# A change to a kernel

A Trainium2 kernel in Tile. Each change is traced through the code before it is run; then its result is given, and at the end why.

## The inputs

From the reference program:

~~~python
D_MODEL = 2048
BATCH = 1
SEQ = 256
DEPTH = 2
MEM_LEN = 256
RET_HEADS = 4
RET_WIDTH = D_MODEL // 4
RET_DV = RET_WIDTH // RET_HEADS
RET_DK = RET_DV
RET_CHUNK = 128
S5_WIDTH = D_MODEL // 4
S5_GROUP = 16
S5_GROUPS = S5_WIDTH // S5_GROUP
S5_STATE = 64
DIFF_WIDTH = D_MODEL // 2
DIFF_HEADS = 8
DIFF_DV = DIFF_WIDTH // DIFF_HEADS
DIFF_DQK = DIFF_DV // 2
Q_BLOCK = 128
REL_BUCKETS = 32
REL_MAX_DIST = 128
X_HEADS = 4
X_HEAD_DIM = 128
X_WIDTH = X_HEADS * X_HEAD_DIM
D_FF = 4 * D_MODEL
EPS = 1e-6
MIX_WIDTH = RET_WIDTH + S5_WIDTH + DIFF_WIDTH
RET_QK_W = RET_HEADS * RET_DK
DIFF_QK_W = DIFF_HEADS * 2 * DIFF_DQK
IN_SIZES = (RET_QK_W, RET_QK_W, RET_WIDTH, RET_WIDTH, S5_WIDTH, DIFF_QK_W, DIFF_QK_W, DIFF_WIDTH)
IN_WIDTH = int(sum(IN_SIZES))
IN_SPLITS = tuple(int(v) for v in np.cumsum(IN_SIZES)[:-1])
kernel_name = 'hybrid_ret_s5_diffattn_block'
~~~

The reference program's inputs, by name, type and shape:

~~~text
x: float32 [1, 256, 2048]
mem: float32 [1, 256, 2048]
positions: int32 [1, 256]
rel_bias: float32 [32, 8]
w_in: float32 [2, 2048, 5632]
w_out: float32 [2, 2048, 2048]
lam_re: float32 [2, 32, 64]
lam_im: float32 [2, 32, 64]
log_dt: float32 [2, 32]
b_re: float32 [2, 32, 64, 16]
b_im: float32 [2, 32, 64, 16]
c_re: float32 [2, 32, 16, 64]
c_im: float32 [2, 32, 16, 64]
d_skip: float32 [2, 512]
w_glu: float32 [2, 512, 512]
lam_q1: float32 [2, 64]
lam_k1: float32 [2, 64]
lam_q2: float32 [2, 64]
lam_k2: float32 [2, 64]
g_subln: float32 [2, 128]
w_xq: float32 [2, 2048, 512]
w_xkv: float32 [2, 2048, 1024]
w_xo: float32 [2, 512, 2048]
w_up: float32 [2, 2048, 8192]
w_down: float32 [2, 8192, 2048]
g_mix_pre: float32 [2, 2048]
g_mix_post: float32 [2, 2048]
g_mem: float32 [2, 2048]
g_x_pre: float32 [2, 2048]
g_x_post: float32 [2, 2048]
g_mlp_pre: float32 [2, 2048]
g_mlp_post: float32 [2, 2048]
~~~

## The kernel

This version passes the check below. Parts that the changes do not touch are left out, as marked.

~~~python
import math
from contextlib import ExitStack
import concourse.bass as bass
import concourse.tile as tile
from concourse import mybir
from concourse._compat import with_exitstack
F32 = mybir.dt.float32
F32R = mybir.dt.float32r
I32 = mybir.dt.int32
BF16 = mybir.dt.bfloat16
AF = mybir.ActivationFunctionType
ALU = mybir.AluOpType
# ... lines 13 to 15 left out
P = 128
D = 2048
S = 256
NK = D // P
L = 2
# ... lines 21 to 23 left out
DKW = 384
C_RQ, C_RK, C_RV, C_RG, C_DV = 0, 1, 2, 3, 4
G_SU, G_DQ, G_DK = 0, 2, 6
def inv_2pi_parts(n, bits=12):
    from fractions import Fraction
    pi = Fraction(31415926535897932384626433832795028841971693993751058209749445923, 10 ** 64)
    r = 1 / (2 * pi)
    out = []
    for _ in range(n):
        e = 0
        while r * Fraction(2) ** e < 2 ** (bits - 1):
# ... lines 35 to 37 left out
        out.append(float(part))
        r -= part
    return out
class Trunk:
    def __init__(self, ctx, tc, ins, out):
        self.ctx, self.tc, self.nc, self.i, self.out = ctx, tc, tc.nc, ins, out
        self.bg = []
# ... lines 45 to 50 stand in the diff
    def nm(self, s):
        self.uid += 1
        return f"{s}_{self.uid}"
    def pool(self, name, bufs=1, space=None, ctx=None, **kw):
        if space is not None:
            kw["space"] = space
        return (ctx or self.ctx).enter_context(self.tc.tile_pool(name=name, bufs=bufs, **kw))
    def sm(self, tag="sm"):
        return self.ps_sm.tile([P, 512], F32, tag="sm", name=self.nm("sm"))
    def tick(self, n=1):
        for _ in range(n):
            while self.bg:
                try:
                    next(self.bg[0])
                    break
                except StopIteration:
                    self.bg.pop(0)
            else:
                return
    def pause(self, n):
        for _ in range(n):
            yield
    def lanes(self, *gens):
        gens = list(gens)
        while gens:
            for g in list(gens):
                if next(g, 0) is not None:
                    gens.remove(g)
                else:
                    yield
    def drain(self, upto=None):
        while self.bg and (upto is None or upto in self.bg):
            self.tick()
    def consts(self):
# ... lines 85 to 95 stand in the diff
        nc.vector.tensor_scalar(m[:, 0:n], ss, scale, EPS, ALU.mult, ALU.add)
        nc.gpsimd.tensor_tensor(out=out, in0=m[:, 0:n], in1=self.mhalf[:, 0:n], op=ALU.pow)
    def square_sum(self, src, accum, n=512):
        j = self.tmp.tile([P, 512], BF16, tag="junk", name=self.nm("junk"), bufs=1)
        self.nc.scalar.activation(j[:, 0:n], src, AF.Square, accum_out=accum)
    def split_act(self, hi, lo, src):
        self.nc.scalar.copy(out=hi, in_=src)
        self.nc.vector.tensor_tensor(out=lo, in0=src, in1=hi.bitcast(F32), op=ALU.subtract)
    def plan(self):
# ... lines 105 to 111 stand in the diff
                for g in groups + [G_DQ + 2 * half, G_DQ + 2 * half + 1, G_DK + 2 * half, G_DK + 2 * half + 1]:
                    yield from chunk("w_inb", g, range(4))
                yield from chunk("w_ina", C_DV + half, range(8))
            for ks in (self.KO, self.KD):
                for c in range(2):
                    yield from chunk("w_out", c, ks)
# ... lines 118 to 130 left out
    def fetch(self):
        key = next(self.todo, None)
        if key is None:
            return
        src = self.i[key[0]]
        for k in key[1]:
# ... lines 137 to 148 stand in the diff
            n = len(self.have)
            self.fetch()
            if len(self.have) == n:
                break
        key, hi, lo = self.have.pop(0)
        assert key == (name, idx), (key, name, idx)
        return hi, lo
    def T8(self, slot, shape, dt=F32R, name="t"):
# ... lines 157 to 164 stand in the diff
            self.nc.vector.scalar_tensor_tensor(out=hT[j][:, q, 1, ts_], in0=src[:, q, :], scalar=g, in1=hi.bitcast(F32), op0=ALU.mult, op1=ALU.subtract)
# ... lines 166 to 174 stand in the diff
        ps = self.sm()
        for q in range(4):
            nc.tensor.transpose(ps[:, q * P:(q + 1) * P], src[:, q * P:(q + 1) * P], self.ident)
        ts_ = slice(t * P, (t + 1) * P)
        self.scale_split(hT, j, ts_, ps.rearrange("p (a b) -> p a b", a=4), gcol)
# ... lines 180 to 196 stand in the diff
        ss = self.tmp.tile([P, 4], F32, tag="tiny", name=self.nm("ss"), bufs=8)
        for j in range(4):
            self.square_sum(self.x[:, t, j * 512:(j + 1) * 512], ss[:, j:j + 1])
        return self.total_rstd(ss)
    def total_rstd(self, ss):
        tot = self.tmp.tile([P, 4], F32, tag="tiny", name=self.nm("tot"), bufs=8)
        self.nc.vector.tensor_reduce(out=tot[:, 0:1], in_=ss, axis=AX.X, op=ALU.add)
        r = self.tmp.tile([P, 1], F32, tag="rs", name=self.nm("rs"), bufs=8)
        self.rstd(r, tot[:, 0:1], 1.0 / D, 1)
        return r
    def mm_A(self, a, lhs, kp, w, t, first, last):
        hi, lo = w
        for kk in range(2):
            h = lhs(2 * kp + kk)
            xh, xl = h[:, 0, t * P:(t + 1) * P], h[:, 1, t * P:(t + 1) * P]
            self.nc.tensor.matmul(a, lhsT=xh, rhs=hi[:, kk, :], start=first and kk == 0, stop=False)
            self.nc.tensor.matmul(a, lhsT=xh, rhs=lo[:, kk, :], start=False, stop=False)
            self.nc.tensor.matmul(a, lhsT=xl, rhs=hi[:, kk, :], start=False, stop=last and kk == 1)
    def acc2(self):
        return self.ps_acc.tile([P, 2, 512], F32, tag="acc", name=self.nm("acc"))
    def proj_A(self, lhs, nk, wap, c, sink, arg=None, kps=None, lag=(0, 0)):
        acc = self.acc2()
        kps = kps or list(range(nk // 2))
        n = len(kps)
        ws = {}
        def do(t, p):
            if self.first is not None and p % 2 == 0 and next(self.first, 0) is not None:
                self.first = None
            if p not in ws:
                ws[p] = self.wpiece(*wap, c, kps[p])
            self.mm_A(acc[:, t, :], lhs, kps[p], ws[p], t, p == 0, p == n - 1)
        l0, l1 = lag
        order = []
        p1 = 0
        for p in range(n):
            order.append((0, p))
            behind = l0 if p < n // 2 else l1
            while p1 <= p - behind:
                order.append((1, p1))
                p1 += 1
        for t, p in order:
            do(t, p)
            if t == 0:
                self.tick(self.nt)
        if l1:
            sink(acc, arg, 0, 1)
        for p in range(p1, n):
            do(1, p)
        if l1:
# ... lines 246 to 251 stand in the diff
        ws = []
        for kp in range(nk // 4):
            w = self.wpiece(*wap, c, kp)
            if split:
                self.mm_Bt(acc, rhs, kp, w, 0, kp == 0, kp == nk // 4 - 1)
                ws.append(w)
            else:
                hi, lo = w
                if halves:
                    for t in range(2):
                        self.mm_Bh(acc[:, t, :], rhs, kp, hi, lo, slice(t * P, (t + 1) * P), kp == 0, kp == nk // 4 - 1)
                    self.tick(self.nt)
                    continue
                for kk in range(4):
                    k = 4 * kp + kk
                    h = rhs(k)
                    for t in range(2):
                        a, cs = acc[:, t, 0:S], slice(t * P, (t + 1) * P)
                        nc.tensor.matmul(a, lhsT=hi[:, kk, cs], rhs=h[:, 0, :], start=(k == 0), stop=False)
                        nc.tensor.matmul(a, lhsT=hi[:, kk, cs], rhs=h[:, 1, :], start=False, stop=False)
                        nc.tensor.matmul(a, lhsT=lo[:, kk, cs], rhs=h[:, 0, :], start=False, stop=(k == nk - 1))
            self.tick(self.nt)
        for kp, w in enumerate(ws):
            self.mm_Bt(acc, rhs, kp, w, 1, kp == 0, kp == nk // 4 - 1)
        if split or halves:
            lo = self.tmp.tile([P, 2, S], F32, tag="f512", name=self.nm("ul"), bufs=2)
            nc.scalar.copy(out=lo, in_=acc[:, :, S:2 * S])
            s = self.tmp.tile([P, 2, S], F32, tag="b512", name=self.nm("us"), bufs=2)
            nc.vector.tensor_tensor(out=s, in0=acc[:, :, 0:S], in1=lo, op=ALU.add)
# ... lines 281 to 283 left out
    def mm_Bh(self, a, rhs, kp, hi, lo, cs, first, last):
        nc = self.nc
        turned = cs.start > 0 and not first
        for wide in ((False, True) if turned else (True, False)):
            for kk in range(4):
                h = rhs(4 * kp + kk)
                if wide:
                    nc.tensor.matmul(a, lhsT=hi[:, kk, cs], rhs=h, start=first and kk == 0, stop=last and turned and kk == 3)
                else:
                    nc.tensor.matmul(a[:, 0:S], lhsT=lo[:, kk, cs], rhs=h[:, 0, :], start=False, stop=last and not turned and kk == 3)
    def mm_Bt(self, acc, rhs, kp, w, tt, first, last):
        nc = self.nc
        hi, lo = w
        for kk in range(4):
            h = rhs(4 * kp + kk)[:, :, tt * P:(tt + 1) * P]
            for t in range(2):
# ... lines 300 to 306 stand in the diff
        t, ah, al, acc, f = (wk(F32) for _ in range(5))
        ii = wk(I32)
        v.tensor_scalar(t, ang, 4097.0, None, ALU.mult)
        v.tensor_tensor(out=f, in0=t, in1=ang, op=ALU.subtract)
        v.tensor_tensor(out=ah, in0=t, in1=f, op=ALU.subtract)
        v.tensor_tensor(out=al, in0=ang, in1=ah, op=ALU.subtract)
        v.tensor_scalar(acc, al, c[3], None, ALU.mult)
        for a, cc in ((ah, c[4]), (al, c[2]), (ah, c[3])):
            v.scalar_tensor_tensor(out=acc, in0=a, scalar=cc, in1=acc, op0=ALU.mult, op1=ALU.add)
        for a, cc in ((al, c[1]), (ah, c[2]), (al, c[0]), (ah, c[1]), (ah, c[0])):
            v.tensor_scalar(ii, a, cc, None, ALU.mult)
            v.scalar_tensor_tensor(out=f, in0=a, scalar=cc, in1=ii, op0=ALU.mult, op1=ALU.subtract)
            v.tensor_tensor(out=acc, in0=acc, in1=f, op=ALU.add)
        v.tensor_copy(ii, acc)
        v.tensor_tensor(out=f, in0=acc, in1=ii, op=ALU.subtract)
        v.scalar_tensor_tensor(out=t, in0=f, scalar=0.5, in1=f, op0=ALU.is_gt, op1=ALU.subtract)
# ... lines 323 to 330 stand in the diff
        v.tensor_scalar(x, a, -87.0, 88.0, ALU.max, ALU.min)
        v.tensor_scalar(k, x, 1.4426950408889634, None, ALU.mult)
        v.scalar_tensor_tensor(out=r, in0=k, scalar=-0.693359375, in1=x, op0=ALU.mult, op1=ALU.add)
        v.scalar_tensor_tensor(out=r, in0=k, scalar=2.12194440e-4, in1=r, op0=ALU.mult, op1=ALU.add)
        cs = [1.0 / math.factorial(n) for n in range(10)]
        v.tensor_scalar(p, r, cs[9], None, ALU.mult)
        for n in range(8, 0, -1):
            v.scalar_tensor_tensor(out=p, in0=p, scalar=cs[n], in1=r, op0=ALU.add, op1=ALU.mult)
        v.tensor_scalar(k, k, 127.0, 8388608.0, ALU.add, ALU.mult)
        v.scalar_tensor_tensor(out=out, in0=p, scalar=1.0, in1=k.bitcast(F32), op0=ALU.add, op1=ALU.mult)
    def params(self):
        nc, i, cp = self.nc, self.i, self.cp
        v = nc.vector
        sc = self.T8(6, [P, 2048], F32, "par")
        used = [0]
        class Scratch:
            def tile(_, shape, dt, name=None):
                n = 1
                for s_ in shape[1:]:
                    n *= s_
                a = sc[:, used[0]:used[0] + n]
                used[0] += n
                if dt != F32:
                    a = a.bitcast(dt)
                if len(shape) > 2:
                    names = "abcd"[:len(shape) - 1]
                    a = a.rearrange(f"p ({' '.join(names)}) -> p {' '.join(names)}", **{names[k]: shape[k + 1] for k in range(len(names))})
                return a
        wp = Scratch()
        if True:
            pt = wp.tile([P, PT_N], F32)
# ... lines 362 to 367 stand in the diff
            dt_ = cp.tile([P, 2, 32], F32, name="tabd")
            self.tabd = dt_
            for r in range(2):
                v.tensor_tensor(out=dt_[:, r].rearrange("p (g h) -> p g h", g=4), in0=part("tab")[:, 8 * r:8 * r + 8].unsqueeze(1).to_broadcast([P, 4, 8]),
# ... lines 372 to 434 stand in the diff
            v.reciprocal(out=den, in_=den)
            v.tensor_scalar(nr, pr[:, 1, :], -1.0, None, ALU.add)
            ni = pi[:, 1, :]
            self.fz = cp.tile([P, 2, 32], F32, name="fz")
            v.tensor_tensor(out=t1, in0=nr, in1=lr, op=ALU.mult)
            v.tensor_tensor(out=t2, in0=ni, in1=li, op=ALU.mult)
            v.tensor_tensor(out=t1, in0=t1, in1=t2, op=ALU.add)
            v.tensor_tensor(out=self.fz[:, 0, :], in0=t1, in1=den, op=ALU.mult)
            v.tensor_tensor(out=t1, in0=ni, in1=lr, op=ALU.mult)
            v.tensor_tensor(out=t2, in0=nr, in1=li, op=ALU.mult)
            v.tensor_tensor(out=t1, in0=t1, in1=t2, op=ALU.subtract)
            v.tensor_tensor(out=self.fz[:, 1, :], in0=t1, in1=den, op=ALU.mult)
            self.lam = cp.tile([P, L], F32, name="lam")
            lv = part("lam").rearrange("p (a x) -> p a x", a=4)
            pr4 = self.tmp.tile([P, 2, L, 64], F32, tag="b512", name="lamp", bufs=2)
            for k in range(2):
                v.tensor_tensor(out=pr4[:, k].rearrange("p l d -> p (l d)"), in0=lv[:, 2 * k, :], in1=lv[:, 2 * k + 1, :], op=ALU.mult)
            sd = wp.tile([P, 2, L], F32, name="lams")
            v.tensor_reduce(out=sd, in_=pr4, axis=AX.X, op=ALU.add)
            ed = wp.tile([P, 2, L], F32, name="lame")
            nc.scalar.activation(ed, sd, AF.Exp)
            v.tensor_tensor(out=self.lam, in0=ed[:, 0, :], in1=ed[:, 1, :], op=ALU.subtract)
            for l in range(L):
                v.tensor_scalar(self.lam[:, l:l + 1], self.lam[:, l:l + 1], 0.8 - 0.6 * math.exp(-0.3 * l), -1.0, ALU.add, ALU.mult)
# ... lines 459 to 461 left out
    def s5_bufs(self, l):
        if l == 0:
            return [self.T8(4, [P, 2048], F32, "ws"), self.T8(5, [P, 2048], F32, "ws"), self.ws2]
        return [self.s5w.tile([P, 2048], F32, name=self.nm("ws")), self.s5w.tile([P, 2048], F32, name=self.nm("ws")), self.s5w.tile([P, 1664], F32, name=self.nm("ws"))]
    def s5_setup(self, l, gate=None):
        nc, i = self.nc, self.i
        v = nc.vector
        bufs = self.s5_bufs(l)
# ... lines 470 to 488 left out
        tb = take(0, 0, 2, 16, 64) if l else self.T8(6, [P, 2, 16, 64], F32, "rt")
# ... lines 490 to 604 left out
    def su_sink(self, acc, arg):
        dst, f = arg
# ... lines 607 to 618 left out
    def s5_main(self, l, st):
# ... lines 620 to 628 left out
        def parts(u):
# ... lines 630 to 667 left out
        def emit(u):
            _, _, toe, cou = parts(u)
# ... lines 670 to 677 left out
            t1 = p.tile([P, 128], F32, tag="gl", name=self.nm("gl"), bufs=2)
            nc.scalar.activation(t1, y, AF.Square)
            v.tensor_scalar(t1, t1, 0.044715, 1.0, ALU.mult, ALU.add)
            t2 = p.tile([P, 128], F32, tag="gl", name=self.nm("gl"), bufs=2)
# ... lines 682 to 695 left out
        wg = self.tp.tile([P, 2, 4, 256], F32, tag="KV", name=self.nm("wg"), bufs=1)
# ... lines 697 to 710 left out
        for c in range(2):
            raw = wg[:, c]
            hl = self.T8(4 + c, [P, 2, 4, 256], F32R, "gw")
            hi, lo = hl[:, 0], hl[:, 1]
# ... lines 715 to 731 left out
    def t5(self):
# ... lines 733 to 737 left out
        cp = self.cp
        th = self.misc[:, 1:2]
        posk, posq = self.ipk[:, 0:256], self.ipk[:, 320:322]
        tb = cp.tile([P, 3, 32], BF16, name="tabs")
# ... lines 742 to 747 left out
        kv = self.tp.tile([P, 2048], F32, tag="KV", name="t5b", bufs=1)
        d = kv[:, 0:DKW].bitcast(I32)
        blocks = ((0, 0, 128, 0), (1, 128, 256, 4096))
        for t, k0, w, _ in blocks:
            nc.gpsimd.tensor_tensor(out=d[:, k0:k0 + w], in0=posq[:, t:t + 1].to_broadcast([P, w]), in1=posk[:, 0:w], op=ALU.subtract)
        near = kv[:, 512:512 + DKW // 2].bitcast(BF16)
# ... lines 754 to 798 left out
        ps = self.sm()
        for q in range(4):
            nc.tensor.transpose(ps[:, q * P:(q + 1) * P], st[:, q * P:(q + 1) * P], self.ident)
        nc.scalar.copy(out=dst[:, :, t * P:(t + 1) * P], in_=ps.rearrange("p (a b) -> p a b", a=4))
    def diff_heads(self, l, srcs, yds):
# ... lines 804 to 808 left out
        def probs(hh):
            bias = p.tile([P, DKW], F32, tag="bias", name=self.nm("bias"), bufs=2)
            nc.gpsimd.dma_start(out=bias, in_=self.biasd[hh])
            e = es[hh] = p.tile([P, 2, DKW], F32, tag="e", name=self.nm("e"), bufs=2)
            nm = p.tile([P, 2, 2], F32, tag="nm", name=self.nm("nm"), bufs=3)
            sm = p.tile([P, 2, 2], F32, tag="smx", name=self.nm("smx"), bufs=3)
# ... lines 815 to 871 left out
    def rope(self, acc, dst, t0=0, t1=2):
        nc = self.nc
        outs = []
        v = nc.vector
        for t in range(2):
            a = self.tmp.tile([P, 8, 64], F32, tag="b512", name=self.nm("ra"), bufs=2)
            b = self.tmp.tile([P, 8, 64], F32, tag="b512", name=self.nm("rb"), bufs=2)
            src = acc[:, t, :].rearrange("p (a b) -> p a b", a=8)
# ... lines 880 to 892 left out
    def ret_heads(self, l, qT, kT, rv, rg, st):
# ... lines 894 to 906 left out
        def apply(h):
            pt = pts.pop(h)
            hs = slice(h * P, h * P + P)
# ... lines 910 to 919 left out
        for t in range(2):
# ... lines 921 to 926 left out
            for h in range(4):
                hs = slice(h * P, h * P + P)
                v.scalar_tensor_tensor(out=o[:, hs], in0=po[t][:, hs], scalar=r[:, h:h + 1], in1=rg[:, t, hs], op0=ALU.mult, op1=ALU.mult)
            yield
            ps = self.sm()
            for h in range(4):
                nc.tensor.transpose(ps[:, h * P:(h + 1) * P], o[:, h * P:(h + 1) * P], self.ident)
            ts_ = slice(t * P, (t + 1) * P)
            self.split_act(yr[:, :, 0, ts_], yr[:, :, 1, ts_], ps.rearrange("p (a b) -> p a b", a=4))
    def silu(self, acc, dst, t0=0, t1=2):
        nc = self.nc
# ... lines 938 to 944 stand in the diff
        c, = arg
        nc = self.nc
        for t in range(t0, t1):
            self.square_sum(acc[:, t, :], self.yss[:, t, c:c + 1])
        cs = slice(c * 512, (c + 1) * 512)
        nc.vector.tensor_tensor(out=self.y[:, t0:t1, cs], in0=acc[:, t0:t1, :], in1=self.gpost[:, cs].unsqueeze(1).to_broadcast([P, t1 - t0, 512]), op=ALU.mult)
    def begin_post(self, gname, l):
        self.y = self.yp.tile([P, 2, D], F32, tag="y", name=self.nm("y"))
        self.gpost = self.yp.tile([P, D], F32, tag="gp", name=self.nm("gp"))
        self.nc.sync.dma_start(out=self.gpost, in_=self.i[gname][l:l + 1, :].to_broadcast([P, D]))
        self.yss = self.tmp.tile([P, 2, 4], F32, tag="yss", name=self.nm("yss"), bufs=2)
    def residual(self, t, rfix=None):
        nc = self.nc
        v = nc.vector
        if rfix is None:
            r = self.total_rstd(self.yss[:, t, :])
        else:
            r2 = self.tmp.tile([P, 1], F32, tag="rs", name=self.nm("r2"), bufs=8)
            v.tensor_tensor(out=r2, in0=rfix, in1=rfix, op=ALU.mult)
            r4 = self.tmp.tile([P, 1], F32, tag="rs", name=self.nm("r4"), bufs=8)
            v.tensor_scalar(r4, r2, r2, 1.0 / D, ALU.mult, ALU.mult)
            tot = self.tmp.tile([P, 4], F32, tag="tiny", name=self.nm("tot"), bufs=8)
            v.tensor_reduce(out=tot[:, 0:1], in_=self.yss[:, t, :], axis=AX.X, op=ALU.add)
            r = self.tmp.tile([P, 1], F32, tag="rs", name=self.nm("rs"), bufs=8)
            self.rstd(r, tot[:, 0:1], r4, 1)
            v.tensor_tensor(out=r, in0=r, in1=r2, op=ALU.mult)
        for j in range(4):
            cs = slice(j * 512, (j + 1) * 512)
            v.scalar_tensor_tensor(out=self.x[:, t, cs], in0=self.y[:, t, cs], scalar=r, in1=self.x[:, t, cs], op0=ALU.mult, op1=ALU.add)
            yield j
    def residual_then_T(self, hT, gcol, rfix=None, late=False):
        rs = []
        for t in range(2):
            with self.tc.high_priority(offset=1000):
# ... lines 979 to 984 left out
        ss = self.tmp.tile([P, 4], F32, tag="tiny", name=self.nm("ss"), bufs=8)
# ... lines 986 to 992 left out
        ones = self.tmp.tile([P, 2, P], F32, tag="b512", name=self.nm("ones"), bufs=2)
        nc.vector.memset(ones[:, 0, :], 1.0)
        ps = self.sm()
# ... lines 996 to 998 left out
        nc.scalar.copy(out=dst, in_=ps[:, 0:S])
    def mem_stat(self):
        nc = self.nc
        self.rmem = self.cp.tile([P, 2], F32, name="rmem")
        for t in range(2):
            ss = self.tmp.tile([P, 4], F32, tag="tiny", name=self.nm("ss"), bufs=8)
            m = self.tp.tile([P, 2048], F32, tag="KV", name=self.nm("mem"), bufs=1)
            self.after(m[:, 0:1], self.rv0)
            nc.gpsimd.dma_start(out=m, in_=self.i["mem"][0, t * P:(t + 1) * P, :])
            yield
            for j in range(4):
                self.square_sum(m[:, j * 512:(j + 1) * 512], ss[:, j:j + 1])
            r = self.total_rstd(ss)
            nc.vector.tensor_copy(self.rmem[:, t:t + 1], r)
            yield
    def plain(self, acc, arg):
        dst, f = arg
        self.nc.scalar.copy(out=dst[:, f:f + 2, :], in_=acc)
    def scaled(self, acc, arg):
        dst, f, row = arg
# ... lines 1019 to 1062 left out
    def cross_out(self, soft, eTs, xyT):
# ... lines 1064 to 1066 left out
        for t in range(2):
# ... lines 1068 to 1077 left out
            ts_ = slice(t * P, (t + 1) * P)
            self.split_act(xyT[:, :, 0, ts_], xyT[:, :, 1, ts_], ps.rearrange("p (a b) -> p a b", a=4))
    def proj_xo(self, l, xyT):
        w = ("w_xo", l)
        lhs = lambda k: xyT[:, k]
        pair = {}
        cur = []
        for t, c in ((0, 0), (0, 1), (1, 0), (0, 2), (1, 1), (0, 3), (1, 2), (1, 3)):
# ... lines 1086 to 1097 left out
            cs = slice(c * 512, (c + 1) * 512)
# ... lines 1099 to 1106 left out
    def down_sink(self, acc, arg, t0, t1):
# ... lines 1108 to 1110 left out
        cs = slice(c * 512, (c + 1) * 512)
# ... lines 1112 to 1120 left out
    def mlp(self, l, hT, rm):
        i = self.i
        for sc in range(4):
            uts = []
            for g in range(8):
                if g % 2 == 0:
                    uts.append(self.T8(4 + g // 2, [P, 4, 2, S], F32R, "uT"))
                self.proj_B(lambda k: hT[k // 4][:, k % 4], NK, ("w_up", l), sc * 8 + g, self.up_sink, (uts[-1][:, 2 * (g % 2):2 * (g % 2) + 2],), split=(sc == 0 and g == 0), halves=True)
            if sc == 0 and not rm:
                for t in range(2):
                    r = self.cp.tile([P, 1], F32, tag="rm", name=self.nm("rm"), bufs=2)
                    self.nc.vector.tensor_copy(r, self.stat_of(t, uts[0]))
                    rm.append(r)
            if sc == 0 and l + 1 < L:
                self.bg.append(self.s5_setup(l + 1, uts[0]))
            for c in range(4):
                self.proj_A(lambda k: uts[k // 4][:, k % 4], 16, ("w_down", l, sc), c, self.down_sink, (sc, c),
                            lag=(0, self.LAG) if (sc, c) == (3, 3) else (0, 0))
    def layer(self, l, hT):
        nc, i = self.nc, self.i
        v = nc.vector
        hk = lambda k: hT[k // 4][:, k % 4]
        w, wb = ("w_ina", l), ("w_inb", l)
        tk = self.TICKS[l]
        self.ahead = self.AHEAD[0 if l == 0 else 1]
        self.rush = l == 0
        self.nt = tk[0]
        with ExitStack() as mx:
            self.mixp = self.pool("mix", ctx=mx, reuse_waits="tile")
            def new(tag):
                return self.mixp.tile([P, 4, S], F32, tag=tag, name=self.nm(tag), bufs=2)
            def vsink(acc, dst, t0, t1):
                for t in range(t0, t1):
                    nc.scalar.activation(dst[:, t, :], acc[:, t, :], AF.Copy, scale=self.r_x[t])
# ... lines 1155 to 1173 stand in the diff
                if self.par is not None:
# ... lines 1175 to 1183 stand in the diff
                self.bg.append(self.ret_heads(l, rq, rk, rvv, rg, st))
                self.nt = tk[2]
                suP = new("dv").rearrange("p f (j c) -> p f j c", j=4)
                for f in range(0, 4, 2):
                    self.proj_B(hk, NK, wb, G_SU + f // 2, self.su_sink, (suP, f))
                self.drain()
            self.nt = tk[3]
            self.rush = False
            self.ahead = self.AHEAD[2]
            with ExitStack() as s5:
# ... lines 1194 to 1196 left out
                self.bg.append(gen)
                if l == 0:
                    gen = self.bg[-1] = self.lanes(gen, self.t5())
                dq, dk, dv = new("dq"), new("dk"), new("dv")
                dvv = dv.rearrange("p (t x) c -> p t (x c)", t=2)
                self.proj_2B(hk, wb, G_DQ, dq)
                self.proj_2B(hk, wb, G_DK, dk)
                self.proj_A(hk, NK, w, C_DV, vsink, dvv)
                self.drain(gen)
            self.nt = tk[4]
            self.ahead = self.AHEAD[3]
            yd = [self.T8(4, [P, 4, 2, S], F32R, "yd"), self.T8(5, [P, 4, 2, S], F32R, "yd")]
            with ExitStack() as df:
                self.dfp = self.pool("df", ctx=df, reuse_waits="tile")
                srcs = [(dq, dk, dvv)]
                self.bg.append(self.diff_heads(l, srcs, yd))
                dq, dk, dv = new("dq"), new("dk"), new("dv")
                srcs.append((dq, dk, dv.rearrange("p (t x) c -> p t (x c)", t=2)))
                self.proj_2B(hk, wb, G_DQ + 2, dq)
                self.proj_2B(hk, wb, G_DK + 2, dk)
                self.proj_A(hk, NK, w, C_DV + 1, vsink, srcs[1][2])
# ... lines 1218 to 1228 left out
        with ExitStack() as cx:
# ... lines 1230 to 1242 left out
            kv = self.tp.tile([P, 2, 1024], F32, tag="KV", name=self.nm("kv"), bufs=1)
# ... lines 1244 to 1249 left out
            for f in range(0, 4, 2):
                self.proj_B(mk, NK, ("w_xk", l), f // 2, self.scaled, (self.kv, f, self.row))
            qT = self.xp.tile([P, 4, S], F32, name=self.nm("xq"))
            xk = lambda k: hx[k // 4][:, k % 4]
            for f in range(0, 4, 2):
                self.proj_B(xk, NK, ("w_xq", l), f // 2, self.plain, (qT, f))
            soft = self.cross_scores(l, qT, rx)
            self.begin_post("g_x_post", l)
            def xvsink(acc, *_):
                for t in range(2):
                    nc.scalar.activation(self.vx[:, t, :], acc[:, t, :], AF.Copy, scale=self.rmem[:, t:t + 1])
            self.proj_A(mk, NK, ("w_xv", l), 0, xvsink)
# ... lines 1262 to 1267 left out
        with ExitStack() as cx:
# ... lines 1269 to 1274 left out
            if l + 1 < L:
                hT = self.newT("hT", 0)
                self.r_x = self.residual_then_T(hT, (l + 1) * 16, rm)
                return hT
            for t in range(2):
                for j in self.residual(t, rm[t]):
# ... lines 1281 to 1291 stand in the diff
        self.cp = self.pool("cp")
        self.tp = self.pool("tp")
        self.wp = self.pool("wp")
        self.tmp = self.pool("tmp")
        self.dp = self.pool("dp", space=DRAM)
        self.ps_acc = self.pool("psacc", bufs=2, space=PSUM)
        self.ps_sm = self.pool("pssm", bufs=4, space=PSUM)
        self.x = self.cp.tile([P, 2, D], F32, name="x")
        self.row = self.cp.tile([P, S], F32, name="row")
# ... lines 1301 to 1312 stand in the diff
def kernel_body(ctx: ExitStack, tc: tile.TileContext, ins: dict, out: bass.AP):
    Trunk(ctx, tc, ins, out).run()
_INS = ['x', 'mem', 'positions', 'rel_bias', 'w_in', 'w_out', 'lam_re', 'lam_im', 'log_dt', 'b_re', 'b_im',
        'c_re', 'c_im', 'd_skip', 'w_glu', 'lam_q1', 'lam_k1', 'lam_q2', 'lam_k2', 'g_subln',
        'w_xq', 'w_xkv', 'w_xo', 'w_up', 'w_down', 'g_mix_pre', 'g_mix_post', 'g_mem',
# ... lines 1318 to 1325 left out
PK, PK_N = spans([("ident", 128), ("gT", 128), ("dsk", 32), ("misc", 8), ("gs", 256)])
PT, PT_N = spans([("inv", 64), ("lre", 32), ("lim", 32), ("ldt", 32), ("lam", 512), ("bdm", 32), ("tab", 16)])
IP_N = 322
def layouts(x):
# ... lines 1330 to 1343 left out
    out["w_ina"] = tile_a(np.concatenate([x["w_in"][:, :, 0:2048], x["w_in"][:, :, 4608:5632]], axis=2))
# ... lines 1345 to 1359 left out
    gT = np.concatenate([x[n].reshape(L * NK, P) for n in ("g_mix_pre", "g_x_pre", "g_mlp_pre", "g_mem")]).T
    dsk = np.tile(x["d_skip"].reshape(L * 16, 32).T, (4, 1))
    lo = [float(b) if b < 16 else float(math.ceil(16 * 8 ** ((b - 16) / 16) - 1e-9)) for b in range(32)]
    lo[0] = -3.0e38
    misc = np.zeros((P, 8), f)
    misc[:, 0] = math.pi / 2
    misc[:, 1] = np.tile(np.array(lo, f), 4)
# ... lines 1367 to 1391 left out
def kernel(**inputs):
# ... lines 1393 to 1398 left out
    arrays, args = {}, {}
    host = layouts({n: _np.asarray(inputs[n]) for n in _INS})
    for name, a in host.items():
        arrays[f"in_{name}_dram"] = a
        args[name] = nc.dram_tensor(f"in_{name}_dram", a.shape, _mybir.dt.from_np(a.dtype), kind="ExternalInput").ap()
# ... lines 1404 to 1409 left out
~~~

## The check

Each version is built for the chip and then run in the instruction-level simulator with its race detector on. The run must end, and the outputs must be finite and agree with the reference within bounds. A version can fail by a data race, a semaphore race, a deadlock, NaN or inf, wrong values, a read of memory that it has not written, or a refusal by the build. The simulator fills memory that was never written with NaN and refuses most reads of bytes that still belong to an earlier tile. Tile gives a tile its slot at its first write; tiles of one tag take their slots in the order in which the code first writes them, while other ready work may be reordered; a deadlock over slots is found when the kernel is built.

## Change 1, to the kernel above

~~~diff
--- before.py
+++ after.py
@@ -45,6 +45,7 @@
         self.first = None
         self.have = []
         self.rush = False
+        self.fresh = True
         self.todo = self.plan()
         self.uid = 0
         self.queue = 0
@@ -85,11 +86,21 @@
         nc, i = self.nc, self.i
         cp = self.cp
         pk = cp.tile([P, PK_N], F32, name="pk")
-        nc.sync.dma_start(out=pk, in_=i["pk"])
+        nc.sync.dma_start(out=pk[:, 0:PK["gT"][1]], in_=i["pk"][:, 0:PK["gT"][1]])
         self.ident, self.gT, self.dsk = (pk[:, PK[n][0]:PK[n][1]] for n in ("ident", "gT", "dsk"))
         self.misc, self.gs = pk[:, PK["misc"][0]:PK["misc"][1]], pk[:, PK["gs"][0]:PK["gs"][1]].rearrange("p (l e) -> p l e", l=L)
         self.mhalf = cp.tile([P, 4], F32, name="mhalf")
         nc.gpsimd.memset(self.mhalf, -0.5)
+        self.rest = (pk[:, PK["gT"][1]:PK_N], i["pk"][:, PK["gT"][1]:PK_N])
+    def warm_up(self):
+        nc = self.nc
+        z = self.tmp.tile([P, 512], BF16, tag="junk", name="warm", bufs=1)
+        nc.vector.memset(z, 0.0)
+        ps = self.sm()
+        for _ in range(self.WARM):
+            nc.tensor.matmul(ps, lhsT=z[:, 0:P], rhs=z, start=True, stop=True)
+        t = self.tmp.tile([P, 4], F32, tag="tiny", name=self.nm("warm"), bufs=8)
+        nc.scalar.copy(out=t, in_=self.mhalf)
     def rstd(self, out, ss, scale, n):
         nc = self.nc
         m = self.tmp.tile([P, 4], F32, tag="tiny", name=self.nm("ms"), bufs=8)
@@ -105,7 +116,9 @@
         for l in range(L):
             def chunk(n, c, kps, *pre):
                 return [(n, (l, *pre, c, k)) for k in kps]
-            for c in (C_RV, C_RG, C_RQ, C_RK):
+            for c, k in self.PAIR:
+                yield "w_ina", (l, (C_RV, C_RG)[c], k)
+            for c in (C_RQ, C_RK):
                 yield from chunk("w_ina", c, range(8))
             for half in range(2):
                 groups = [] if half else [G_SU, G_SU + 1]
@@ -137,12 +150,21 @@
             src = src[k]
         a, b = src.shape[1:]
         raw = self.wp.tile([P, a, b], F32, tag="raw", name=self.nm("raw"), bufs=self.NRAW)
-        self.nc.sync.dma_start(out=raw, in_=src)
+        parts = [raw]
+        if self.fresh:
+            self.fresh = False
+            parts = [raw[:, n:n + 1] for n in range(a)]
+            for n in range(a):
+                self.nc.scalar.dma_start(out=parts[n], in_=src[:, n:n + 1])
+        else:
+            self.nc.sync.dma_start(out=raw, in_=src)
         hi = self.wp.tile([P, a, b], F32R, tag="hi", name=self.nm("hi"), bufs=self.NHL)
         lo = self.wp.tile([P, a, b], F32R, tag="lo", name=self.nm("lo"), bufs=self.NHL)
         with self.tc.high_priority(offset=50 if self.rush else 0):
-            self.nc.scalar.copy(out=hi, in_=raw)
-            self.nc.vector.tensor_tensor(out=lo, in0=raw, in1=hi.bitcast(F32), op=ALU.subtract)
+            for n, r in enumerate(parts):
+                h, w = (hi, lo) if len(parts) == 1 else (hi[:, n:n + 1], lo[:, n:n + 1])
+                self.nc.scalar.copy(out=h, in_=r)
+                self.nc.vector.tensor_tensor(out=w, in0=r, in1=h.bitcast(F32), op=ALU.subtract)
         self.have.append((key, hi, lo))
     def wpiece(self, name, *idx):
         while len(self.have) <= self.ahead:
@@ -157,8 +179,8 @@
         return self.tp.tile(shape, dt, tag=f"T{slot}", name=self.nm(name), bufs=1)
     def newT(self, name, first):
         return [self.T8(first + q, [P, 4, 2, S], F32R, name) for q in range(4)]
-    def scale_split(self, hT, j, ts_, src, gcol):
-        for q in range(4):
+    def scale_split(self, hT, j, ts_, src, gcol, qs=range(4)):
+        for q in qs:
             g = self.gT[:, gcol + 4 * j + q:gcol + 4 * j + q + 1]
             hi = hT[j][:, q, 0, ts_]
             self.nc.scalar.activation(hi, src[:, q, :], AF.Copy, scale=g)
@@ -166,9 +188,13 @@
     def from_T(self, hT, srcT, gcol, room=None):
         for j in range(4):
             raw = room[j // 2][:, j % 2] if room else self.wp.tile([P, 4, S], F32, tag="raw", name=self.nm("rawT"), bufs=self.NRAW)
-            self.nc.sync.dma_start(out=raw, in_=srcT[:, 4 * j:4 * j + 4, :])
-            with self.tc.high_priority(offset=1000 if room else 0):
-                self.scale_split(hT, j, slice(0, S), raw, gcol)
+            cuts = ((0, 1), (1, 2), (2, 4)) if room and j == 0 else ((0, 4),)
+            for c0, c1 in cuts:
+                self.nc.sync.dma_start(out=raw[:, c0:c1], in_=srcT[:, 4 * j + c0:4 * j + c1, :])
+                with self.tc.high_priority(offset=1000 if room else 0):
+                    self.scale_split(hT, j, slice(0, S), raw, gcol, range(c0, c1))
+                if j == 0 and c1 < 4 and room:
+                    yield
             yield
     def build_T(self, hT, src, t, j, gcol):
         nc = self.nc
@@ -180,17 +206,19 @@
     def after(self, dst, src):
         self.nc.gpsimd.tensor_copy(dst, (src[:, 0, 0, 0:1] if len(src.shape) == 4 else src[:, 0, 0:1]).bitcast(F32))
     def load_x(self, t):
-        self.after(self.x[:, t, 0:1], self.hT0[2 + t])
-        self.nc.sync.dma_start(out=self.x[:, t, :], in_=self.i["x"][0, t * P:(t + 1) * P, :])
+        self.after(self.x[:, t, 0:1], self.hT0[3])
+        for c in range(2):
+            cs = slice(c * D // 2, (c + 1) * D // 2)
+            self.nc.gpsimd.dma_start(out=self.x[:, t, cs], in_=self.i["x"][0, t * P:(t + 1) * P, cs])
     def begin(self):
         par = self.params()
         self.r_x = []
-        for n in range(15):
+        for n in range(12):
             next(par, None)
-            if n in (8, 12):
-                self.load_x((n - 8) // 4)
-            if n > 12:
-                self.r_x.append(self.x_stat(n - 13))
+            if n in (6, 8):
+                self.load_x((n - 6) // 2)
+            if n > 9:
+                self.r_x.append(self.x_stat(n - 10))
             yield
         yield from par
     def x_stat(self, t):
@@ -246,6 +274,29 @@
             sink(acc, arg, 1, 2)
         else:
             sink(acc, arg, 0, 2)
+    def proj_pair(self, lhs, wap, cs, sinks, args, lag):
+        accs = [self.acc2(), self.acc2()]
+        ws = {}
+        def do(t, n):
+            c, k = self.PAIR[n]
+            if t == 0:
+                if self.first is not None and c == 0 and k % 2 == 0:
+                    for _ in range(1 if k else 3):
+                        if self.first is not None and next(self.first, 0) is not None:
+                            self.first = None
+                ws[n] = self.wpiece(*wap, cs[c], k)
+            self.mm_A(accs[c][:, t, :], lhs, k, ws[n], t, k == 0, k == 7)
+            if t == 1:
+                del ws[n]
+                if k == 7:
+                    sinks[c](accs[c], args[c], 0, 2)
+        done = 0
+        for n in range(len(self.PAIR)):
+            do(0, n)
+            while done <= n - (lag if n < len(self.PAIR) // 2 else 0):
+                do(1, done)
+                done += 1
+            self.tick(self.nt)
     def proj_B(self, rhs, nk, wap, c, sink, arg=None, split=False, halves=False):
         nc = self.nc
         acc = self.acc2()
@@ -300,7 +351,7 @@
                 a = acc[:, t, 0:512].rearrange("p (u x) -> p u x", u=2)[:, :, tt * P:(tt + 1) * P]
                 nc.tensor.matmul(a, lhsT=hi[:, kk, t * P:(t + 1) * P], rhs=h, start=first and kk == 0, stop=False)
                 nc.tensor.matmul(a, lhsT=lo[:, kk, t * P:(t + 1) * P], rhs=h, start=False, stop=last and kk == 3)
-    def sincos(self, ang, n, sn, cs, wk):
+    def sincos(self, ang, outs, wk):
         nc = self.nc
         v = nc.vector
         c = inv_2pi_parts(5)
@@ -323,8 +374,9 @@
         v.scalar_tensor_tensor(out=f, in0=t, scalar=0.5, in1=t, op0=ALU.is_gt, op1=ALU.subtract)
         v.scalar_tensor_tensor(out=t, in0=f, scalar=-1.0, in1=f, op0=ALU.mult, op1=ALU.max)
         tp = 6.283185
-        nc.scalar.activation(sn, f, AF.Sin, scale=tp)
-        nc.scalar.activation(cs, t, AF.Sin, scale=-tp, bias=self.misc[:, 0:1])
+        for c, sn, cs in outs:
+            nc.scalar.activation(sn, f[:, c], AF.Sin, scale=tp)
+            nc.scalar.activation(cs, t[:, c], AF.Sin, scale=-tp, bias=self.misc[:, 0:1])
     def exp_small(self, out, a, wk):
         v = self.nc.vector
         x, k, r, p = wk
@@ -362,6 +414,7 @@
             part = lambda n: pt[:, PT[n][0]:PT[n][1]]
             inv, lre, li, ldt = part("inv"), part("lre"), part("lim"), part("ldt")
             self.ipk = self.ws2[:, 1664:1664 + IP_N].bitcast(I32)
+            nc.sync.dma_start(out=self.rest[0], in_=self.rest[1])
             nc.sync.dma_start(out=pt, in_=i["pt"])
             nc.gpsimd.dma_start(out=self.ipk, in_=i["ip"])
             pos = self.ipk[:, 320:322]
@@ -372,63 +425,54 @@
                                 in1=part("bdm").rearrange("p (g h) -> p g h", g=4), op=ALU.mult)
             v.tensor_tensor(out=dt_[:, 0], in0=dt_[:, 0], in1=dt_[:, 1], op=ALU.subtract)
             yield
-            N = 32
-            def wk(shape_n, tag):
-                def f(dt):
-                    return wp.tile([P, shape_n], dt, name=self.nm(tag))
-                return f
-            w32, wa = wk(32, "w"), wk(160, "wa")
-            dt, lr, mag = w32(F32), w32(F32), w32(F32)
-            ex = [w32(F32), w32(I32), w32(F32), w32(F32)]
+            w32 = lambda dt=F32, n=32: wp.tile([P, n], dt, name=self.nm("w"))
+            kv = self.tp.tile([P, 2048], F32, tag="KV", name="trigw", bufs=1)
+            NA = 416
+            dt, lr = w32(), w32()
+            magp = w32(n=96)
+            mag = magp[:, 0:32]
+            ex = [w32(), w32(I32), w32(), w32()]
             self.exp_small(dt, ldt, ex)
             yield
             v.tensor_scalar(lr, lre, -1e-4, None, ALU.min)
-            t = w32(F32)
+            t = w32()
             v.tensor_tensor(out=t, in0=lr, in1=dt, op=ALU.mult)
             self.exp_small(mag, t, ex)
             yield
-            tb = self.tmp.tile([P, 512], F32, tag="b512", name="angb", bufs=2)
-            ang, spare = tb[:, 0:160], [tb[:, 160:320], tb[:, 320:480]]
+            tb, tc2 = (self.tmp.tile([P, 512], F32, tag="b512", name=n, bufs=2) for n in ("angb", "angc"))
+            ang = tb[:, 0:NA]
             posf = wp.tile([P, 2], F32, name="posf")
             v.tensor_copy(posf, pos)
             for k in range(2):
                 v.tensor_scalar(ang[:, k * 64:(k + 1) * 64], inv, posf[:, k:k + 1], None, ALU.mult)
-            v.tensor_tensor(out=ang[:, 128:160], in0=li, in1=dt, op=ALU.mult)
-            self.sn = cp.tile([P, 160], F32, name="sn")
-            self.cs = cp.tile([P, 160], F32, name="cs")
-            self.sincos(ang, 160, self.sn, self.cs, lambda dt: wa(dt) if not spare else (spare.pop() if dt == F32 else spare.pop().bitcast(dt)))
-            yield
-            ui, ur = self.sn[:, 128:160], self.cs[:, 128:160]
+            th = ang[:, 320:352]
+            v.tensor_tensor(out=th, in0=li, in1=dt, op=ALU.mult)
+            for k, m in enumerate((4.0, 8.0, 16.0, 32.0, 64.0, 128.0)):
+                v.tensor_scalar(ang[:, 128 + 32 * k:160 + 32 * k], th, m, None, ALU.mult)
+            for k, m in enumerate((2.0, 3.0)):
+                v.tensor_scalar(ang[:, 352 + 32 * k:384 + 32 * k], th, m, None, ALU.mult)
+            self.trig = cp.tile([P, 2, 320], F32, name="trig")
+            self.rot = self.trig[:, :, 128:320].rearrange("p r (n q) -> p r n q", n=6)
+            near = [w32(n=96), w32(n=96)]
+            room = [kv[:, NA * k:NA * k + NA] for k in range(4)] + [tc2[:, 0:NA], w32(n=NA)]
+            self.sincos(ang, ((slice(0, 320), self.trig[:, 1], self.trig[:, 0]), (slice(320, NA), near[1], near[0])),
+                        lambda dt: room.pop() if dt == F32 else room.pop().bitcast(dt))
+            yield
             self.pw = cp.tile([P, 3, 5, 32], F32, name="pw")
             pr, pi = self.pw[:, 1], self.pw[:, 2]
             v.memset(pr[:, 0, :], 1.0)
             v.memset(pi[:, 0, :], 0.0)
-            v.tensor_tensor(out=pr[:, 1, :], in0=mag, in1=ur, op=ALU.mult)
-            v.tensor_tensor(out=pi[:, 1, :], in0=mag, in1=ui, op=ALU.mult)
-            t1, t2 = w32(F32), w32(F32)
-            def cmul(or_, oi, ar, ai, br, bi):
-                v.tensor_tensor(out=t1, in0=ar, in1=br, op=ALU.mult)
-                v.tensor_tensor(out=t2, in0=ai, in1=bi, op=ALU.mult)
-                v.tensor_tensor(out=or_, in0=t1, in1=t2, op=ALU.subtract)
-                v.tensor_tensor(out=t1, in0=ar, in1=bi, op=ALU.mult)
-                v.tensor_tensor(out=t2, in0=ai, in1=br, op=ALU.mult)
-                v.tensor_tensor(out=oi, in0=t1, in1=t2, op=ALU.add)
-            for m in range(2, 5):
-                cmul(pr[:, m, :], pi[:, m, :], pr[:, m // 2, :], pi[:, m // 2, :], pr[:, m - m // 2, :], pi[:, m - m // 2, :])
+            self.m4 = cp.tile([P, 32], F32, name="m4")
+            v.tensor_tensor(out=magp[:, 32:64], in0=mag, in1=mag, op=ALU.mult)
+            v.tensor_tensor(out=magp[:, 64:96], in0=magp[:, 32:64], in1=mag, op=ALU.mult)
+            v.tensor_tensor(out=self.m4, in0=magp[:, 32:64], in1=magp[:, 32:64], op=ALU.mult)
+            for r in range(2):
+                v.tensor_tensor(out=self.pw[:, 1 + r, 1:4, :].rearrange("p m q -> p (m q)"), in0=magp, in1=near[r], op=ALU.mult)
+                v.tensor_tensor(out=self.pw[:, 1 + r, 4, :], in0=self.m4, in1=self.rot[:, r, 0, :], op=ALU.mult)
             nc.scalar.mul(self.pw[:, 0], pi, -1.0)
-            yield
-            self.rot = cp.tile([P, 2, 6, 32], F32, name="rot")
-            a2 = [w32(F32), w32(F32)]
-            cmul(a2[0], a2[1], ur, ui, ur, ui)
-            cmul(self.rot[:, 0, 0, :], self.rot[:, 1, 0, :], a2[0], a2[1], a2[0], a2[1])
-            for n in range(1, 6):
-                b = self.rot[:, :, n - 1, :]
-                cmul(self.rot[:, 0, n, :], self.rot[:, 1, n, :], b[:, 0, :], b[:, 1, :], b[:, 0, :], b[:, 1, :])
-            self.m4 = cp.tile([P, 32], F32, name="m4")
-            v.tensor_tensor(out=t, in0=mag, in1=mag, op=ALU.mult)
-            v.tensor_tensor(out=self.m4, in0=t, in1=t, op=ALU.mult)
-            yield
-            den, nr, t3 = w32(F32), w32(F32), w32(F32)
+            t1, t2 = w32(), w32()
+            yield
+            den, nr, t3 = w32(), w32(), w32()
             v.tensor_tensor(out=den, in0=lr, in1=lr, op=ALU.mult)
             v.tensor_tensor(out=t3, in0=li, in1=li, op=ALU.mult)
             v.tensor_tensor(out=den, in0=den, in1=t3, op=ALU.add)
@@ -938,7 +982,9 @@
         v = nc.vector
         for t in range(2):
             e = self.tmp.tile([P, 512], F32, tag="b512", name=self.nm("se"), bufs=2)
-            nc.scalar.activation(e, acc[:, t, :], AF.Tanh, scale=self.hr_x[t])
+            h = self.dfp.tile([P, 1], F32, name=self.nm("hrx"))
+            v.tensor_scalar(h, self.r_x[t], 0.5, None, ALU.mult)
+            nc.scalar.activation(e, acc[:, t, :], AF.Tanh, scale=h)
             v.tensor_scalar(e, e, 0.5, 0.5, ALU.mult, ALU.add)
             v.scalar_tensor_tensor(out=dst[:, t, :], in0=acc[:, t, :], scalar=self.r_x[t], in1=e, op0=ALU.mult, op1=ALU.mult)
     def post_sink(self, acc, arg, t0, t1):
@@ -1155,19 +1201,15 @@
             with ExitStack() as rp:
                 self.dfp = self.pool("rp", ctx=rp, reuse_waits="tile")
                 self.dec = self.dfp.tile([P, 4, S], F32, name=self.nm("dec"))
-                self.hr_x = []
                 self.csr = self.dfp.tile([P, 2, 2, 64], F32, name=self.nm("csr"))
                 rq, rk, rv = new("dq"), new("dk"), new("dv")
                 rvv = rv.rearrange("p (t x) c -> p t (x c)", t=2)
                 rg = self.dfp.tile([P, 2, 512], F32, tag="rg", name=self.nm("rg"))
-                self.proj_A(hk, NK, w, C_RV, vsink, rvv, lag=(self.LAG, 0))
-                for t in range(2):
-                    n = self.dfp.tile([P, 1], F32, name=self.nm("hrx"))
-                    v.tensor_scalar(n, self.r_x[t], 0.5, None, ALU.mult)
-                    self.hr_x.append(n)
                 self.rv0 = rvv
-                self.nt = tk[5]
-                self.proj_A(hk, NK, w, C_RG, self.silu, rg)
+                def rvsink(acc, dst, t0, t1):
+                    for t in range(t0, t1):
+                        nc.scalar.copy(out=dst[:, t, :], in_=acc[:, t, :])
+                self.proj_pair(hk, w, (C_RV, C_RG), (rvsink, self.silu), (rvv, rg), 0 if l == 0 else self.LAG)
                 self.after(self.dec[:, 0, 0:1], rvv)
                 nc.gpsimd.dma_start(out=self.dec, in_=i["c_dec"])
                 self.nt = tk[1]
@@ -1175,9 +1217,11 @@
                     self.drain(self.par)
                     self.par = None
                 for t in range(2):
-                    v.tensor_scalar(self.csr[:, 0, t], self.cs[:, t * 64:(t + 1) * 64], self.r_x[t], None, ALU.mult)
-                    v.tensor_scalar(self.csr[:, 1, t], self.sn[:, t * 64:(t + 1) * 64], self.r_x[t], None, ALU.mult)
+                    v.tensor_scalar(self.csr[:, :, t], self.trig[:, :, t * 64:(t + 1) * 64], self.r_x[t], None, ALU.mult)
                 self.proj_A(hk, NK, w, C_RQ, self.rope, rq)
+                for t in range(2):
+                    v.tensor_scalar(self.csr[:, :, t], self.csr[:, :, t], self.r_x[t], None, ALU.mult)
+                self.nt = tk[5]
                 self.proj_A(hk, NK, w, C_RK, self.rope, rk)
                 self.row_of(self.row, self.r_x)
                 st = {}
@@ -1281,11 +1325,12 @@
                     cs = slice(j * 512, (j + 1) * 512)
                     nc.sync.dma_start(out=self.out[0, t * P:(t + 1) * P, cs], in_=self.x[:, t, cs])
     LAG = 4
-    PAUSE = 8
+    WARM = 9
+    PAIR = [(c, k) for k in range(5) for c in range(2)] + [(0, 5), (0, 6), (1, 5), (0, 7), (1, 6), (1, 7)]
     DIFF = [(4 * h, 4 * h + 2, 4 * h + 3, 4 * h + 6) for h in range(4)] + [(16, 19, 25, 27), (18, 21, 27, 29), (25, 27, 29, 31), (27, 29, 31, 33)]
     KO, KD = [2, 3, 0, 1, 4, 5], [6, 7]
     AHEAD = (2, 2, 2, 2, 2, 2, 2)
-    TICKS = ((2, 1, 2, 2, 1, 2), (1, 1, 1, 1, 1, 1))
+    TICKS = ((1, 1, 2, 2, 1, 2), (1, 1, 1, 1, 1, 1))
     NRAW, NHL = 3, 5
     def run(self):
         nc = self.nc
@@ -1301,12 +1346,13 @@
         self.s5d = [[self.dp.tile([P, 1280], F32, name=f"s5d_{l}_{u}") for u in range(8)] for l in range(L)]
         self.rotd = [self.dp.tile([P, 8, 2, 128], F32, name=f"rotd_{l}") for l in range(L)]
         self.consts()
+        self.warm_up()
         hT = self.newT("hT", 0)
         self.hT0 = hT
         self.first = self.from_T(hT, self.i["xT"], 0, [self.T8(4 + c, [P, 2, 4, S], F32, "xr") for c in range(2)])
         self.ws2 = self.T8(7, [P, 2048], F32, "ws2")
         self.par = self.begin()
-        self.bg += [self.par, self.pause(self.PAUSE), self.s5_setup(0), self.mem_stat()]
+        self.bg += [self.par, self.s5_setup(0), self.mem_stat()]
         for l in range(L):
             hT = self.layer(l, hT)
 @with_exitstack
~~~

### Trace

1. The hunks in order.
- `__init__`: adds `self.fresh`.
- `consts`: the `pk` load is cut at `PK["gT"][1]`, which is 256 if `spans` packs in order. The remainder (columns 256 to `PK_N`: dsk, misc, gs) is kept in `self.rest`.
- `warm_up`: new; tags "junk" and "tiny", one "sm" PSUM tile, nine matmuls.
- `plan`: RV/RG pieces in `PAIR` order.
- `fetch`: the first piece is loaded and split slice by slice, on the scalar queue.
- `scale_split`/`from_T`: j=0 is cut in three, with extra yields.
- `load_x`/`begin`: gpsimd DMAs in two halves, new trip numbers.
- `proj_pair`: two accumulators at once.
- `sincos`/`params`: wider angles (416), direct multiples in place of complex powers, a "KV" tile `trigw`.
- `silu`, `layer`: RV without r_x, per-call `h`, `csr` scaled again between RQ and RK.
- Constants and `run`: `WARM`, `PAIR`, `TICKS`; no pause generator.

2. Does anything read the late `pk` columns before `self.rest` is loaded? The load `nc.sync.dma_start(out=self.rest[0], in_=self.rest[1])` stands in `params` before its first yield, so at `begin` trip n=0. Uses of `misc` are `bias=self.misc[:, 0:1]` in `sincos` and `th` in `t5`, both traced later. `gs` and `dsk` belong to heads and S5. `s5_setup(0)` is in `self.bg` behind `par`, and `tick` takes `self.bg[0]` until exhausted. `from_T` reads only `gT`, columns 128 to 255, inside the first load. This holds provided `ident`, `gT` lead, and `spans([("ident", 128), ("gT", 128), ...` lists them first. The read is traced after the write.

3. `warm_up`: `z` is [128,512] BF16, `lhsT=z[:, 0:P]`, `rhs=z`, output [128,512] F32, one bank of 2 KiB. Both operands are bf16 and written by `nc.vector.memset(z, 0.0)`. Each of the nine matmuls has `start=True`, so each overwrites. Nobody reads `ps`; its slot is released after the last matmul. The tile `t` [P,4] is written by a scalar copy of `mhalf`, memset by gpsimd in `consts`. "junk" has bufs=1 and the same shape and dtype as in `square_sum`, so no size changes. `self.tmp`, `ps_sm` must exist before the call: both are made in the printed lines of `run` before `self.consts()`. A PSUM tile without a reader raises no rule shown.

4. `plan` against `proj_pair`. `PAIR` for k 0..4: (0,0),(1,0),...,(0,4),(1,4); then (0,5),(0,6),(1,5),(0,7),(1,6),(1,7): 16 entries, each k of 0..7 once for each c. `plan` yields `"w_ina", (l, (C_RV, C_RG)[c], k)`, a tuple of key and index as `chunk` makes with `(l, *pre, c, k)`. `wpiece(*wap, cs[c], k)` with `wap = ("w_ina", l)` gives idx (l, C_RV or C_RG, k). The keys agree in order, so the assertion holds. Inside a generator `for c, k in self.PAIR` shares the name c with `chunk`'s own parameters, but those are local to `chunk`; then `for c in (C_RQ, C_RK)` rebinds c.

5. Slots of "hi"/"lo" under `proj_pair` with NHL 5. `ahead` is 2: `while len(self.have) <= self.ahead` makes three in `have`, pops one. So at `do(0,n)` pieces through n+2 have been written in code order. With l=1, lag=4: at n=4, `done <= 0` runs do(1,0). At n=4 `wpiece` emits the fetch of piece 6, whose slot (6 mod 5 = 1) is piece 1's, still to be read by do(1,1), emitted at n=5. Is it a deadlock? In code order PE has do(0,4), do(1,0), do(0,5), do(1,1). Piece 6 waits on do(1,1), which in code order stands behind do(0,5), needing piece 5; piece 5 (slot 0) waits on do(1,0), in code order behind do(0,4), needing piece 4. Chain: piece 4 has slot 4, free. Then do(0,4), do(1,0), then piece 5, do(0,5), do(1,1), piece 6. No cycle among these. Emission order has the write of piece 6 before do(0,4), but a slot wait only delays the ACT and DVE copies.

6. Could other work that depends on the copies of piece 6 be needed by do(1,1)? Do(1,1) needs hT and piece 1 only. In layer 1 hT comes from `residual_then_T`, emitted earlier. Old code used `proj_A` with `lag=(self.LAG, 0)`: order (0,p), then (1,p1) while p1 <= p-4, the same distance of four with the same NHL and ahead, so the arithmetic above was already that of the passing kernel in its first half. In the second half (n >= 8) the lag is 0: at n=8 `done` runs 4..8, all pieces 4..8 released.

7. In layer 0 lag is 0: do(0,n) then do(1,n). hT needed for k: `lhs(2*kp+kk)`, so k=0 needs hT chunks 0,1, both in j=0. `first` generator trips: with cuts (0,1),(1,2),(2,4): yields after cut 1 (c1=1<4), cut 2 (c1=2<4), cut 3 has c1=4 so only the outer yield. That is three nexts for j=0. At c==0, k=0, `range(1 if k else 3)` makes three nexts: all of j=0 written, chunks 0..3. At k=2 one next: j=1, chunks 4..7, needed by k=2 (4,5) and 3. k=4 gives j=2 (8..11); k=6 gives j=3 (12..15). `next(self.first, 0) is not None`: a yield of None keeps it alive; default 0 would end it. After k=6 `first` has yielded four times for j and is not exhausted, so `self.first` is non-None until something calls next. The later `proj_A` for RQ has `if self.first is not None and p % 2 == 0 and next(...)`, which ends it. (1,k) appears after (0,k) for every k: for (1,5) chunks 10,11 already in. Layer 1 has `self.first` None.

8. `from_T` is called with `room` of two [P,2,4,S] tiles of T4, T5; `room[j // 2][:, j % 2]` is [P,4,S]. Slices `raw[:, c0:c1]` are loaded, then `scale_split(..., range(c0, c1))` indexes `src[:, q, :]` with q in c0..c1-1, within the loaded portion. With room absent, one cut and one yield as before. Bytes written before read.

9. `fetch` first piece: `src` is [P,a,b]; `parts[n] = raw[:, n:n+1]`, `hi[:, n:n+1]`, all 3-D. With a=2 the loop makes two DMAs on the scalar queue. Had a been 1, `len(parts)==1` gives the whole tile. hi is written before lo in each slice. `self.fresh` is cleared. A scalar-queue DMA is HWDGE per the Trainium skill's page on DMA, and no cast is made.

10. `proj_pair` PSUM. `acc2` is [P,2,512] F32, 4 KiB, two banks; `ps_acc` bufs=2 is four banks, `ps_sm` four: eight total, unchanged. Both accumulators held through the pair. Accumulation: each (c,t) is its own bank, `a = accs[c][:, t, :]` 512 F32; first matmul k==0, kk==0 start, last k==7, kk==1 stop. Interleaved groups sit in different banks, so a start clears only its own bank. Sinks run at k==7, t==1: (0,7) is entry 13, (1,7) is entry 15. At that point do(0,13) and do(1,13) have run in order. Does anything else in the background take an "acc" tile while both are held? `tick` steps `par` and, once `par` is exhausted, the generators behind it in `self.bg`. If `params`, `s5_setup` or `mem_stat` called `acc2`, the third tile would have to wait for a release that stands later on PE. Printed uses of `acc2` are the projections; the printed background generators use `self.sm()`. S5 bodies are left out in part.

11. Sinks and r_x at layer 0. `silu` reads `self.r_x[t]`; `begin` appends when n > 9: n=10 and n=11. Ticks inside `proj_pair`: `self.nt = tk[0]` = 1, one per n, sixteen iterations. The RV sink at n=13 uses no r_x. The RG sink runs inside `do(1,15)`, before tick 16, so 15 ticks have run. `begin` trips: each tick is one yield; trips n=0..11 are ticks 1..12. So r_x has two entries by tick 12. In layer 1, r_x was set by `residual_then_T`.

12. How does `params` line up with n: `next(par, None)` once per trip. Its first segments include the `pk` rest load. Load of x at n=6 and 8 with t = 0 and 1; x_stat at n=10, 11 with t = 0, 1. `after(self.x[:, t, 0:1], self.hT0[3])`: reads `src[:, 0, 0, 0:1]` of hT0[3], a 4-D tile. Is hT0[3] written by then in code order? Tick n+1 runs trip n, after do(.., n). Trip 6 runs in the tick after PAIR entry 6, which is (0,3). hT0[3] is written by `first` j=3, called at c==0, k==6: entry 11, i.e. n=11. So at trip 6 `self.after(self.x[:, 0, 0:1], self.hT0[3])` reads hT0[3] before any write is traced. Is that certain? Check the trips.

13. Check the tick arithmetic. Within the loop at n=0, do(0,0), do(1,0), then `self.tick(1)`, i.e. begin trip 0. So trip t runs at the end of loop n=t, if `self.bg[0]` is `par` and it yields each trip. PAIR entries: 0 (0,0), 1 (1,0), 2 (0,1), 3 (1,1), 4 (0,2), 5 (1,2), 6 (0,3), 7 (1,3), 8 (0,4), 9 (1,4), 10 (0,5), 11 (0,6). By n=6 nexts: three at entry 0 (j=0) and one at entry 4 (j=1). By n=8: one more at entry 8, (0,4), k=4 (j=2). j=3 only at n=11. Does some left-out line advance `first` earlier? In `layer`, lines between `self.nt = tk[0]` and the pair are printed save none relevant; `self.first` is consumed only in `proj_A` and `proj_pair`. Before the change, load_x used n=8 and hT0[2], n=12 and hT0[3], with nt=2 in `proj_A` RV at p ticks: after p=3 trips 0..7, after p=4 trips 8,9 (hT0[2] written at p=4), after p=6 trips 12,13 (hT0[3] written at p=6). That old timing matched exactly; the new one does not.

14. What does the read meet? hT0[3] is a T3 tile with no prior write; it has no slot at its first traced access, which is a read by `nc.gpsimd.tensor_copy`. That is a read of memory never written; a builder refusal of a slotless tile would be the other form. Could `trip` be delayed by an earlier occupant of `self.bg`? `self.bg += [self.par, ...]` puts `par` first and `self.bg` starts as `[]`.

15. Remaining places. `trig` layout: slices 0..320 hold angles 0..127 rope, 128..319 the six multiples; `near` gets 320..415, th, 2th, 3th: 96 columns. `self.trig[:, 0]` receives cosine and `[:, 1]` sine, matching `csr[:, 0]` cosine. `room` has six entries; `sincos` calls `wk` six times after the change (five F32 and `ii`), so `pop` suffices. `rot` real is index 0, cosine. `pw[:, 1]` takes near[0], the cosine: right. `csr` scaled twice for RK: RV now lacks r_x, so RK carries r_x squared; consistent. `row_of` and residue unaffected.

16. Weighing. All schedules trace the gpsimd copy from hT0[3] before its write, since program order is fixed. The `KV` tile `trigw` releases after `sincos`, and `mem_stat` comes later, so no rival fault precedes it. The forecast is that hT0[3] is read unwritten at trip 6, met before the numbers matter. Residual doubt: whether the builder reports it as a slotless read or the simulator as an unwritten one.

Verdict before the run: it reads memory that it has not written, or goes out of bounds (chance of passing: 7 in 100).

### Result

The version read memory that it had not written, or went out of bounds.

~~~text
RuntimeError: Attempt to read data for sbuf tensor hT_6_116 (id: 15) accessed memory that's uninitialized
~~~

## Trying a fix

Steps 12 to 14 found this fault. The message's `hT_6_116` fits `hT0[3]`: two names in `warm_up` take counts 1 and 2, then `newT` takes 3 to 6. The repair must gate trips 6 and 8 on tiles already written: `hT0[1]` from entry 4 and `hT0[2]` from entry 8. Keeping the trips leaves x_stat at 10 and 11, before `silu`.

~~~diff
--- before.py
+++ after.py
@@ -207,5 +207,5 @@
         self.nc.gpsimd.tensor_copy(dst, (src[:, 0, 0, 0:1] if len(src.shape) == 4 else src[:, 0, 0:1]).bitcast(F32))
     def load_x(self, t):
-        self.after(self.x[:, t, 0:1], self.hT0[3])
+        self.after(self.x[:, t, 0:1], self.hT0[1 + t])
         for c in range(2):
             cs = slice(c * D // 2, (c + 1) * D // 2)
~~~

Each gate now reads a tile that `from_T` has written in code order, one of them in the same loop pass just before the tick. No tile, slot or trip count is added. The printed scratch needs stay below 2048 columns. The remaining risk is a fault hidden behind the first: `s5_setup(0)` likely starts at entry 12 inside the pair, the wider angles may lose accuracy, or a left-out line may still use an old name. Chance of passing: 80 in 100.

The patched version passed the check.

The run confirms that gates on `hT0[1]` and `hT0[2]` remove the unwritten read; the patched version was not run on a chip. The patch cures the fault, since both gate tiles are written earlier in code order. It gives up holding the loads of x until the last `from_T` tile. The other place to mend is `begin`: both loads at trip 11 or later, and both `x_stat` calls moved behind them but no later than trip 14, still ahead of `silu`. That `s5_setup(0)` starts at entry 12 was a guess at left-out lines.

## Why change 1 failed

A `tensor_copy` needs an earlier write to the bytes that it reads. That rule is the simulator's, shown by the message. Before the change the order of the code kept it: the old gates, at trips 8 and 12, read `hT0[2]` and `hT0[3]` in turn, each after `from_T` had written it.

The code shows a chip would only lose the intended delay: the copied element is overwritten by the two DMAs covering the whole row of `self.x` before `x_stat` reads it. Not run on a chip.

The trace in hindsight. Steps 12 and 13 decided it; their counts for the new order hold. Step 13's account of the old order is false in one part: "hT0[3] written at p=6". In the old `proj_A`, `do` advanced `self.first` at even p for t = 1 too, so do(1,0), which ran right after do(0,4) and its ticks, wrote `hT0[3]`. The old read at trip 12 was still after that write, so the forecast does not depend on it.

Step 6 is false: "the arithmetic above was already that of the passing kernel in its first half". With eight pieces the old first half is p = 0 to 3, where p1 <= p - 4 admits no second-row group; at p = 4 the lag is 0 and groups 0 to 4 run together, so the old order never put (0,5) before (1,1). Step 5's own chain still finds no cycle, and the patched version has that order.

The message settles step 14's doubt: the read was built and the simulator refused it. Step 10 rested partly on left-out S5 lines.

To carry over. When work stepped by ticks is retimed together with the generator that writes its inputs, recount both on the new order and check that the bytes of every tile read, even one read merely as a gate, are written earlier in code order; the same loop pass will do if the write stands before the tick.
